# A change to a kernel

A Trainium2 kernel in raw Bass. Each change is traced through the code before it is run; then its result is given, and at the end why.

## The inputs

From the reference program:

~~~python
D_MODEL = 1024
BATCH = 1
SEQ = 256
DEPTH = 2
N_MIXERS = 3
RET_HEADS = 4
RET_QK_DIM = D_MODEL // RET_HEADS
RET_V_DIM = 2 * D_MODEL // RET_HEADS
RET_CHUNK = 256
S5_WIDTH = D_MODEL
S5_GROUP = 16
S5_GROUPS = S5_WIDTH // S5_GROUP
S5_STATE = 64
S5_CHUNK = 1024
S5_DT_MIN = 1e-3
S5_DT_MAX = 1e-1
MOBA_HEADS = 8
MOBA_HEAD_DIM = D_MODEL // MOBA_HEADS
MOBA_BLOCK = 256
MOBA_TOPK = 3
MOBA_Q_CHUNK = 32
D_FF = 3584
N_EXPERTS = 8
TOP_K = 2
MOE_BLOCK = 256
NORM_EPS = 1e-6
NEG_INF = -1e30
kernel_name = 'hybrid_retention_s5_moba_moe_trunk'
~~~

The reference program's inputs, by name, type and shape:

~~~text
x: float32 [1, 256, 1024]
norm_mix: float32 [2, 1024]
norm_ffn: float32 [2, 1024]
norm_final: float32 [1024]
ret_w_in: float32 [1, 1024, 6144]
ret_gn: float32 [1, 2048]
ret_w_out: float32 [1, 2048, 1024]
s5_w_in: float32 [1, 1024, 1024]
s5_a_re: float32 [1, 64, 64]
s5_a_im: float32 [1, 64, 64]
s5_log_step: float32 [1, 64]
s5_b_re: float32 [1, 64, 64, 16]
s5_b_im: float32 [1, 64, 64, 16]
s5_c_re: float32 [1, 64, 16, 64]
s5_c_im: float32 [1, 64, 16, 64]
s5_d: float32 [1, 1024]
s5_w_out: float32 [1, 1024, 2048]
moba_w_in: float32 [0, 1024, 3072]
moba_w_out: float32 [0, 1024, 1024]
ffn_w_gate: float32 [1, 1024, 3584]
ffn_w_up: float32 [1, 1024, 3584]
ffn_w_down: float32 [1, 3584, 1024]
moe_router: float32 [1, 1024, 8]
moe_w_gate: float32 [1, 8, 1024, 3584]
moe_w_up: float32 [1, 8, 1024, 3584]
moe_w_down: float32 [1, 8, 3584, 1024]
~~~

## The kernel

This version passes the check below. Parts that the changes do not touch are left out, as marked.

~~~python
import math
from contextlib import ExitStack
import numpy as np
import concourse.bass as bass
from concourse import mybir
F32 = mybir.dt.float32
F32R = mybir.dt.float32r
I32 = mybir.dt.int32
ALU = mybir.AluOpType
ACT = mybir.ActivationFunctionType
AX_X = mybir.AxisListType.X
P = 128
# ... lines 13 to 32 left out
SLOTS = P
EC = 896
ESTEPS = FF // EC
EFT = EC // P
# ... lines 37 to 53 left out
SMALL_SLOTS = SLOTS // 2
HALF_EC = EC // 2
# ... lines 56 to 58 left out
SMALL_BLOCKS = [(kind, s, part) for s in range(ESTEPS) for kind in ("gate", "up", "down") for part in range(2)]
EXPERT_UNITS = 2 * len(BLOCKS)
START = 16
TURNS = (FIRST, 1, 4, 2, 5, 6, 3, 7)
def small_positions():
    after, k = {}, START
    for stage in range(len(LIGHT) * ESTEPS):
        for at in range(6):
            after[k] = 6 * stage + at
            k += 2 if at in (3, 5) else 1
    return after
SMALL_AFTER = small_positions()
def small_after(k):
    return SMALL_AFTER.get(k)
def block_of(ranks, k):
    return ranks[k // len(BLOCKS)], k % len(BLOCKS)
def unit_of(blocks, i):
    kind, s, part = blocks[i // 2]
    return kind, s, 2 * part + i % 2
def down_tiles(u):
    return (0,) if u == 0 else (2 * u - 1, 2 * u)
def unit_width(kind, u):
    return len(down_tiles(u)) * D if kind == "down" else 2 * EC
def units_in_order(behind):
    order = []
    for k in range(len(WHOLE) * len(BLOCKS)):
        for ranks, at in ((WHOLE, k), (LIGHT, small_after(k - behind))):
            if at is not None:
                q, b = block_of(ranks, at)
                order += [(q, 2 * b), (q, 2 * b + 1)]
    return order
ORDER = units_in_order(1)
USED_ORDER = units_in_order(0)
MOE_END = MOE_U0 + EXPERTS * EXPERT_UNITS
assert len(ORDER) == EXPERTS * EXPERT_UNITS
NUMBER = {of: MOE_U0 + m for m, of in enumerate(ORDER)}
DONE = {NUMBER[of]: MOE_U0 + m + 1 for m, of in enumerate(USED_ORDER)}
def done_at(n):
    return DONE.get(n, n + 1)
def is_whole(n):
    return not MOE_U0 <= n < MOE_END or ORDER[n - MOE_U0][0] in WHOLE
SPLIT_UNITS = [n for n in range(MOE_END + 2 * EXPERT_UNITS) if is_whole(n)]
SPLIT_NUMBER = {n: m for m, n in enumerate(SPLIT_UNITS)}
assert all(is_whole(n) for n in range(MOE_END - RAW, MOE_END))
def splits(n):
    return SPLIT_NUMBER[n] + 1
def split_slot(n):
    return SPLIT_NUMBER[n] % SPLIT
def split_width(n):
    if n < MOE_U0:
        return UNIT
    i = ORDER[n - MOE_U0][1] if n < MOE_END else (n - MOE_END) % EXPERT_UNITS
    kind, s, u = unit_of(BLOCKS, i)
    return unit_width(kind, u)
LENT = 4
S5_OUT_U0 = S5_U0 + S5_IN_UNITS
assert S5_OUT_U0 % RAW == 0 and FFN_UNITS % RAW == 0 and EXPERT_UNITS % RAW == 0
C_IDENT = 0
C_EVEN = C_IDENT + P
C_ODD = C_EVEN + 1
C_EPS = C_ODD + 1
C_ZERO = C_EPS + 1
C_LOW = C_ZERO + 1
# ... lines 122 to 181 left out
def trunk(nc, A, consts, out):
    with ExitStack() as ctx:
# ... lines 184 to 186 left out
        def place(name, shape, dt, offset):
            return nc.alloc_sbuf_tensor_at(name, [P, *shape], dt, offset=base + offset)
# ... lines 189 to 192 left out
        SMALL = 98304 + 4 * C_LOADED
        H_OFF = SMALL + 5120
        resid = place("residual", [TT, D], F32, H_OFF)
        hn = place("normed_rows", [TT, D], F32, H_OFF + 8192)
        xt_hi = place("x_transposed_hi", [KT, SEQ], F32R, H_OFF + 16384)
        xt_lo = place("x_transposed_lo", [KT, SEQ], F32R, H_OFF + 24576)
        K_OFF = H_OFF + 32768
        cos_t = place("cos_table", [QUARTERS, QPAIRS * KEPT], F32, K_OFF)
        sin_t = place("sin_table", [QUARTERS, QPAIRS * KEPT], F32, K_OFF + 8192)
        b_first = place("b_times_abar", [STEP - 1, 2, PAIRS, GROUP_W], F32, K_OFF + 16384)
        b_last = place("b_times_abar_cubed", [1, 2, PAIRS, GROUP_W], F32, 98304 + 4 * C_DECAY)
        b_pow = [[b_first[:, i, j, :, :] if i < STEP - 1 else b_last[:, 0, j, :, :] for j in range(2)] for i in range(STEP)]
        W_OFF = K_OFF + 28672
# ... lines 206 to 226 left out
        p4 = place("param_tmp4", [P], F32, T_OFF + 2560)
        p5 = place("param_tmp5", [P], F32, T_OFF + 3072)
        p6 = place("param_tmp6", [P], F32, T_OFF + 3584)
        u_t = place("u_transposed", [KT, SEQ], F32, H_OFF + 8192)
        c_in = [place(f"c_{part}", [KT, 2, STATES], F32, H_OFF + 8192 + 4096 * j) for j, part in enumerate(("re", "im"))]
        late_tmp = [place(f"c_tmp{i}", [PAIRS, GROUP_W], F32, H_OFF + 8192 + 2048 * i) for i in range(2)]
        c_pow = place("c_times_abar", [STEP, 2, PAIRS, GROUP_W], F32, W_OFF + 24576)
        bt = place("b_transposed", [QKT, 2, STEP, P], F32, W_OFF)
        ct = [place(f"c_padded{i}", [STEP, 2, QKT, P], F32, W_OFF + 8192 + 8192 * i) for i in range(2)]
        b_pad = place("b_padded", [STEP, 2, QPAIRS, 32], F32, 0)
        scan = place("scan", [2, QPAIRS * KEPT], F32, 8192)
        scan_tmp = place("scan_tmp", [QPAIRS * KEPT], F32, 12288)
        turned = place("turned", [QPAIRS * KEPT], F32, 14336)
        states = [place(f"states{i}", [2, QPAIRS * KEPT], F32, 16384 + 4096 * i) for i in range(2)]
        mag_t = [place(f"magnitude_table{i}", [QPAIRS, KEPT], F32, 24576 + 2048 * i) for i in range(2)]
        direct = [place(f"direct{i}", [QKT, STEP - 1, 32], F32, 28672 + 768 * i) for i in range(2)]
        glu_gate = place("glu_gate", [TT, 512], F32, W_OFF + 24576)
        glu_out = place("glu_out", [TT, 512], F32, W_OFF + 28672)
        spare = [place(f"weights_spare{i}", [UNIT], F32, offset)
                 for i, offset in enumerate((W_OFF + 24576, W_OFF + 32768, H_OFF + 16384, H_OFF + 24576))]
        gain_row = place("ffn_gain_row", [D], F32, K_OFF)
        hn_t = place("rows_transposed", [TT, KT, P], F32, K_OFF + 4096)
        xg_hi = place("gathered_hi", [KT, SLOTS], F32R, K_OFF + 12288)
        xg_lo = place("gathered_lo", [KT, SLOTS], F32R, K_OFF + 16384)
        y_rows = place("expert_rows", [D], F32, K_OFF + 20480)
        pick = place("pick", [TT, SLOTS], F32, K_OFF + 24576)
        pick_g = place("pick_gated", [TT, SLOTS], F32, K_OFF + 25600)
        put_g = place("put_gated", [TT, P], F32, K_OFF + 26624)
        y_small = place("small_expert_rows", [512], F32, K_OFF + 4096)
        x_small = place("small_gathered", [KT, SMALL_SLOTS], F32, K_OFF + 6144)
        act_t_small = place("small_act_transposed", [EFT, SMALL_SLOTS], F32, K_OFF + 8192)
        act_small = place("small_act_rows", [HALF_EC], F32, K_OFF + 9984)
        final_gain = place("final_gain_row", [D], F32, H_OFF + 16384)
        slot_rows = place("slot_rows", [D], F32, H_OFF + 20480)
        back = [[place(f"row_back{t}{j}", [D], F32, W_OFF + 24576 + 8192 * t + 4096 * j) for j in range(2)] for t in range(TT)]
        to_slots = nc.dram_tensor("rows_by_slot", (DISPATCH_ROWS, D), F32, kind="Internal").ap()
        from_slots = [nc.dram_tensor(f"results_by_slot{p}", (1 + SLOTS * n, D), F32, kind="Internal").ap()
                      for p, n in enumerate((LAST, EXPERTS))]
        small_at = [SMALL]
        def small(name, shape, dt=F32):
            size = -(-4 * math.prod(shape) // 32) * 32
            small_at[0] += size
            assert small_at[0] <= H_OFF
            return place(name, shape, dt, small_at[0] - size)
        late_at = [K_OFF + 27648]
        def late_small(name, shape, dt=F32):
            size = -(-4 * math.prod(shape) // 32) * 32
            late_at[0] += size
            assert late_at[0] <= W_OFF
            return place(name, shape, dt, late_at[0] - size)
        gains = small("gains", [7 * KT])
        g_gn = gains[:, 4 * KT:6 * KT]
        d_skip = gains[:, 6 * KT:7 * KT]
        ssq = small("sum_of_squares", [TT])
        std = small("std", [TT])
        ssq_half = small("sum_of_squares_half", [2, TT])
        first_mean = small("mean_square_of_first_half", [TT])
        rstd = small("rstd", [TT])
        rstd_sq = small("rstd_squared", [TT])
        rstd_row = small("rstd_of_columns", [SEQ])
        rstd_diag = [place(f"rstd_diagonal{i}", [TT, P], F32, offset) for i, offset in enumerate((W_OFF + 24576, 12288))]
        bn_s = small("bn_stats", [TT, 6])
        bn_a = small("bn_mean_var", [TT, 2])
        hstd = small("head_std", [TT])
# ... lines 291 to 337 left out
        two = small("over_two_experts", [TT, 2])
# ... lines 339 to 341 left out
        PS = ctx.enter_context(nc.psum_tensor("PS", [P, 8, 512], F32))
        ident = cst[:, C_IDENT:C_IDENT + P]
# ... lines 344 to 348 left out
        def flat(rows):
            return rows[:, :, :].rearrange("p t f -> p (t f)")[:, 0:EC]
        def act_tiles(act_t):
            return act_t[:, :, :, :].rearrange("p t f c -> p (t f) c")[:, 0:EFT, :]
# ... lines 353 to 459 left out
        silu_small = sem("small_silu_done")
        mult_small = sem("small_act_rows_done")
# ... lines 462 to 475 left out
        slots_landed = sem("slot_rows_landed")
        y_sent = sem("expert_rows_sent")
        rows_back = sem("rows_back")
        top_done = sem("top_done")
        exp_done = sem("exp_done")
        chosen_done = sem("chosen_done")
        chosen_counted = sem("chosen_counted")
        rank_done = sem("rank_done")
        keys_done = sem("keys_done")
        pick_ready = sem("pick_ready")
        pick_g_ready = sem("pick_gated_ready")
        gathered = sem("gathered")
        xg_hi_ready = sem("gathered_hi_ready")
        xg_lo_ready = sem("gathered_lo_ready")
        put_t_done = sem("put_transposed")
        put_ready = sem("put_ready")
        y0_copied = sem("expert_rows0_copied")
        y1_copied = sem("expert_rows1_copied")
        scattered = sem("scattered")
        scatter_added = sem("scatter_added")
        first_half_done = sem("last_expert_first_half_done")
        sum_ready = sem("sum_of_half_ready")
        squares_done = sem("squares_of_half_done")
        rest_ready = sem("std_of_first_half_ready")
        scaled_ready = sem("gain_applied")
        out0_ready = sem("out0_ready")
        out1_ready = sem("out1_ready")
        stored = sem("output_stored")
        dve_self = sem("vector_self")
        act_self = sem("scalar_self")
        pool_self = sem("gpsimd_self")
        last_halves = [(t, dh) for dh in range(2) for t in range(TT)]
        def half_of(rows, t, dh):
            return rows[:, t, dh * 512:dh * 512 + 512]
        def count(static, e=None, per=0):
            return static if e is None else e * per + static
        def expert_source(w_gate, w_up, w_down, kind, s, u):
            if kind == "down":
                rows = w_down[s * EC:(s + 1) * EC, :].rearrange("(p k) n -> p k n", p=P)
                return rows[:, down_tiles(u)[0]:down_tiles(u)[-1] + 1, :]
            w = w_gate if kind == "gate" else w_up
            return w[2 * u * P:(2 * u + 2) * P, s * EC:(s + 1) * EC].rearrange("(k p) n -> p k n", p=P)
        def ffn_sources(w_gate, w_up, w_down):
            units = []
            for s in range(STEPS + 1):
                if s < STEPS:
                    for w in (w_gate, w_up):
                        for half in range(2):
                            units.append((4, w[half * 512:half * 512 + 512, s * FC:(s + 1) * FC]))
                if s > 0:
                    for half in range(2):
                        r = (s - 1) * FC + half * 256
                        units.append((2, w_down[r:r + 256, :]))
            return units
        def static_sources():
            w_in, w_out = A["ret_w_in"][0], A["ret_w_out"][0]
            units = []
            def head_out(h):
                return [(2, w_out[h * DV + a:h * DV + a + 256, :]) for a in (0, 256)]
            for h in range(HEADS):
                units.append((8, w_in[:, h * DK:(h + 1) * DK]))
                units.append((8, w_in[:, D + h * DK:D + (h + 1) * DK]))
# ... lines 538 to 554 left out
        def _(sp):
# ... lines 556 to 597 left out
            for q in LIGHT:
                unfilled = 1 + q * SLOTS + SMALL_SLOTS
                sp.dma_start(from_slots[0][unfilled:unfilled + SLOTS - SMALL_SLOTS, :],
                             zeros[0:SLOTS - SMALL_SLOTS, :]).then_inc(nothing_landed, 16)
            def first_pass():
                expert = {FIRST: 0}
                for m, (q, i) in enumerate(ORDER):
# ... lines 605 to 631 left out
        def _(pool):
# ... lines 633 to 637 left out
            def tt(o, a, b, op):
                link(nc.gpsimd.tensor_tensor(o, a, b, op))
            def ts(o, a, x, y, op0, op1):
                link(nc.gpsimd.tensor_scalar(o, a, x, y, op0, op1))
            q = slice(0, PAIRS)
# ... lines 643 to 760 left out
            def pad_b(q):
# ... lines 762 to 764 left out
                m = slice(QPAIRS * q, QPAIRS * (q + 1))
                for g, col in enumerate((C_LOW, C_HIGH)):
                    c = slice(GROUP_W * g, GROUP_W * (g + 1))
# ... lines 768 to 822 left out
            ts(room[:, :], is_small[:, :], float(SMALL_SLOTS - SLOTS), float(SLOTS), ALU.mult, ALU.add)
# ... lines 824 to 884 left out
            def send_small(q):
                pool.wait_ge(y_small_copied, LIGHT.index(q) + 1)
                for dh in range(2):
                    pool.dma_start(from_slots[0][1 + q * SLOTS:1 + q * SLOTS + SMALL_SLOTS, dh * 512:dh * 512 + 512],
                                   y_small[dh * SMALL_SLOTS:(dh + 1) * SMALL_SLOTS, :]).then_inc(y_small_sent, 16)
# ... lines 890 to 921 left out
        def _(act):
# ... lines 923 to 972 left out
            def dense():
                for i in range(FFN_UNITS):
                    for s in range(STEPS):
                        f0 = ffn_first(s)
                        if i in (6, 7) and s == 0:
                            act.wait_ge(c_turned, 1)
                            for g in range(2):
                                h = slice(STATES * g, STATES * (g + 1))
# ... lines 981 to 984 left out
                        if i == f0 + 5:
                            act.wait_ge(gate_scaled, s + 1)
                            nc.scalar.activation(gated[:, :, :], gated[:, :, :], ACT.Silu).then_inc(silu_done, 1)
# ... lines 988 to 996 left out
            def expert_work(i, number, s0, e=None):
                if i in silu_at:
# ... lines 999 to 1001 left out
                    nc.scalar.activation(flat(gated), flat(PS[:, 0:2, :]), ACT.Silu).then_inc(silu_done, 1)
                if i in evac_at:
                    s = s0 + evac_at[i]
                    act.wait_ge(act_t_done, count(s + 1 - STEPS, e, ESTEPS))
                    copy(act_tiles(ht_hi[evac_at[i] % 2]), flat(PS[:, 2:4, :]).rearrange("p (f c) -> p f c", f=EFT)).then_inc(act_hi, 1)
# ... lines 1007 to 1016 left out
            q = slice(0, PAIRS)
            nc.scalar.activation(dt[q, :], log_step[q, :], ACT.Exp).then_inc(dt_done, 1)
            def evac_yt(h):
# ... lines 1020 to 1022 left out
                for ft in range(FT):
                    ins = nc.scalar.activation(ht_hi[h // (HEADS - 1)][:, :, ft, :], PS[:, 2:4, ft * P:(ft + 1) * P], ACT.Copy,
                                               scale=g_gn[:, h * FT + ft:h * FT + ft + 1])
                ins.then_inc(yt_hi, 1)
            def gate_silu():
                act.wait_ge(rstd_done, 1)
                for t in range(TT):
                    ins = nc.scalar.activation(gated[:, t, :], PS[:, t, :], ACT.Silu, scale=rstd[:, t:t + 1])
# ... lines 1031 to 1085 left out
            def pad_c(q):
# ... lines 1087 to 1090 left out
                for g in range(2):
                    h = slice(STATES * g, STATES * (g + 1))
# ... lines 1093 to 1102 left out
            def magnitudes(q):
                c = slice(QPAIRS * q, QPAIRS * (q + 1))
# ... lines 1105 to 1110 left out
            def gelu(q):
                act.wait_ge(sy_added, q + 1)
                k = slice(2 * q, 2 * q + 2)
                nc.scalar.activation(u_t[:, k, :], u_t[:, k, :], ACT.Gelu_apprx_tanh).then_inc(gelu_done, 1)
            def gelu_hi(q):
                act.wait_ge(gelu_done, q + 1)
                act.wait_ge(used, S5_OUT_U0)
                k = slice(2 * q, 2 * q + 2)
# ... lines 1119 to 1173 left out
                nc.scalar.activation(r_exp[:, t, :], logit[:, t, :], ACT.Exp, bias=neg_top[:, t:t + 1]).then_inc(exp_done, 1)
            for half, (there, ready) in enumerate(((half_gathered, half_hi_ready), (gathered, xg_hi_ready))):
                act.wait_ge(there, 1)
                for kt in range(4 * half, 4 * half + 4):
                    ins = nc.scalar.activation(xg_hi[:, kt, :], PS[:, 2 + half, kt % 4 * P:(kt % 4 + 1) * P], ACT.Copy,
                                               scale=gains[:, 3 * KT + kt:3 * KT + kt + 1])
                ins.then_inc(ready, 1)
            split_hi(MOE_U0 + 2)
            def gather_hi(g):
                act.wait_ge(gathered, g)
                copy(xg_hi[:, :, :], PS[:, 0:2, :].rearrange("p a (b c) -> p (a b) c", c=SLOTS)).then_inc(xg_hi_ready, 1)
            def y_out(done, n_sent, e=None):
                act.wait_ge(used, count(done, e, EXPERT_UNITS))
                if n_sent is not None:
                    act.wait_ge(y_sent, count(16 * n_sent, e, 16))
                copy(y_rows[:, 0:512], PS[:, 4, :]).then_inc(y0_copied, 1)
            def last_y_out():
                act.wait_ge(first_half_done, 1)
                act.wait_ge(y_sent, 16 * (len(WHOLE) - 1))
                copy(y_rows[:, 0:512], PS[:, 4, :]).then_inc(y0_copied, 1)
            def gather_small(q):
                act.wait_ge(gathered, 1 + TURNS.index(q))
                copy(x_small[:, :, :], PS[:, 6, :].rearrange("p (b c) -> p b c", c=SMALL_SLOTS)).then_inc(x_small_ready, 1)
            def after_small(j):
                q, b = block_of(LIGHT, j)
                kind, s, part = SMALL_BLOCKS[b]
                done = ESTEPS * LIGHT.index(q) + s
                if kind == "gate" and part:
                    act.wait_ge(used, done_at(NUMBER[q, 2 * b + 1]))
                    if done:
                        act.wait_ge(turned_small, done)
                    nc.scalar.activation(act_small[:, :], PS[:, 6, 0:HALF_EC], ACT.Silu).then_inc(silu_small, 1)
                elif kind == "down" and s == ESTEPS - 1:
                    if part == 0 and q < LIGHT[-1]:
                        gather_small(q + 1)
                    elif part:
                        act.wait_ge(used, done_at(NUMBER[q, EXPERT_UNITS - 1]))
                        if q > LIGHT[0]:
                            act.wait_ge(y_small_sent, 32 * LIGHT.index(q))
                        copy(y_small[:, :], PS[:, 7, :]).then_inc(y_small_copied, 1)
            def after_small_turn(j):
                q, b = block_of(LIGHT, j)
                kind, s, part = SMALL_BLOCKS[b]
                if kind == "up" and part:
                    act.wait_ge(turned_small, ESTEPS * LIGHT.index(q) + s + 1)
                    copy(act_t_small[:, :, :], PS[:, 6, 0:HALF_EC].rearrange("p (f c) -> p f c", f=EFT)).then_inc(act_small_ready, 1)
            def first_pass():
                for at, q in enumerate(WHOLE):
                    number = lambda i: NUMBER[q, i]
                    for i in range(EXPERT_UNITS):
                        l = EXPERT_UNITS * at + i
                        expert_work(i, number, STEPS + ESTEPS * at)
                        if i == 2 and at:
                            y_out(done_at(NUMBER[WHOLE[at - 1], EXPERT_UNITS - 1]), at - 1 if at > 1 else None)
                        if i == EXPERT_UNITS - 2 and q != LAST:
                            gather_hi(1 + TURNS.index(WHOLE[at + 1]))
                        elif i == EXPERT_UNITS - 2:
                            act.wait_ge(put_t_done, 1)
                            copy(put_g[:, :, :], PS[:, 0, 0:2 * P].rearrange("p (a b) -> p a b", a=2)).then_inc(put_ready, 1)
                        if l == 2 * START:
                            gather_small(LIGHT[0])
                        j = small_after((l - 6) // 2) if l % 2 == 0 else None
                        if j is not None:
# ... lines 1237 to 1285 left out
        def _(dve):
# ... lines 1287 to 1291 left out
            def tt(o, a, b, op):
                return nc.vector.tensor_tensor(o, a, b, op)
# ... lines 1294 to 1298 left out
            def norm_rows():
# ... lines 1300 to 1305 left out
                for t in range(TT):
                    nc.vector.tensor_scalar(act_rows[:, t, 0:P], ident, rstd[:, t:t + 1], None, ALU.mult)
                tt(rstd_sq[:, :], rstd[:, :], rstd[:, :], ALU.mult).then_inc(rstd_sq_ready, 1)
            def norm_later(i, n):
# ... lines 1310 to 1319 left out
                for t in range(TT):
                    ins = nc.vector.tensor_scalar(rstd_diag[i - 1][:, t, :], ident, rstd[:, t:t + 1], None, ALU.mult)
# ... lines 1322 to 1369 left out
            def expert_work(i, number, s0, e=None):
# ... lines 1371 to 1377 left out
                if i in evac_at:
# ... lines 1379 to 1381 left out
                    tt(act_tiles(ht_lo[b]), flat(PS[:, 2:4, :]).rearrange("p (f c) -> p f c", f=EFT),
# ... lines 1383 to 1421 left out
            def evac_yt(h):
                dve.wait_ge(yt_hi, h + 1)
                for ft in range(FT):
                    ins = nc.vector.scalar_tensor_tensor(
                        out=ht_lo[h // (HEADS - 1)][:, :, ft, :], in0=PS[:, 2:4, ft * P:(ft + 1) * P], scalar=g_gn[:, h * FT + ft:h * FT + ft + 1],
                        in1=ht_hi[h // (HEADS - 1)][:, :, ft, :].bitcast(F32), op0=ALU.mult, op1=ALU.subtract)
                    if ft % 2:
# ... lines 1429 to 1479 left out
            def gelu_lo(q):
                k = slice(2 * q, 2 * q + 2)
# ... lines 1482 to 1625 left out
                link(nc.vector.tensor_scalar(most[:, :], most[:, :], 0.5, None, ALU.is_gt))
                nc.vector.tensor_copy(over[:, :], most[:, :]).then_inc(keys_done, 1)
                dve.wait_ge(keys_done, 1)
            def gather_lo(g):
                dve.wait_ge(xg_hi_ready, g)
                tt(xg_lo[:, :, :], PS[:, 0:2, :].rearrange("p a (b c) -> p (a b) c", c=SLOTS), xg_hi[:, :, :].bitcast(F32),
                   ALU.subtract).then_inc(xg_lo_ready, 1)
            def add_scattered(i):
                t, dh = last_halves[i]
                dve.wait_ge(scattered, i + 1)
                return tt(half_of(resid, t, dh), half_of(resid, t, dh), PS[:, 2 + 4 * t + dh, :], ALU.add)
            def add_back(p, t, j):
                dve.wait_ge(rows_back, 64 * (p + 1))
                dve.wait_ge(shares_ready, 1)
                link(nc.vector.scalar_tensor_tensor(out=resid[:, t, :], in0=back[t][j][:, :], scalar=share[:, j, t:t + 1],
                                                    in1=resid[:, t, :], op0=ALU.mult, op1=ALU.add))
            def y_out(done, n_sent, e=None):
                dve.wait_ge(used, count(done, e, EXPERT_UNITS))
                if n_sent is not None:
                    dve.wait_ge(y_sent, count(16 * n_sent, e, 16))
                nc.vector.tensor_copy(y_rows[:, 512:1024], PS[:, 5, :]).then_inc(y1_copied, 1)
            def last_y_out():
                dve.wait_ge(used, MOE_END)
                dve.wait_ge(y_sent, 16 * (len(WHOLE) - 1))
                nc.vector.tensor_copy(y_rows[:, 512:1024], PS[:, 5, :]).then_inc(y1_copied, 1)
            def after_small(j):
                q, b = block_of(LIGHT, j)
                kind, s, part = SMALL_BLOCKS[b]
                if kind == "up" and part:
                    dve.wait_ge(silu_small, ESTEPS * LIGHT.index(q) + s + 1)
                    dve.wait_ge(used, done_at(NUMBER[q, 2 * b + 1]))
                    tt(act_small[:, :], act_small[:, :], PS[:, 6, 0:HALF_EC], ALU.mult).then_inc(mult_small, 1)
            def first_pass():
                for at, q in enumerate(WHOLE):
                    number = lambda i: NUMBER[q, i]
                    for i in range(EXPERT_UNITS):
                        l = EXPERT_UNITS * at + i
                        expert_work(i, number, STEPS + ESTEPS * at)
                        if i == 2 and at:
                            y_out(done_at(NUMBER[WHOLE[at - 1], EXPERT_UNITS - 1]), at - 1 if at > 1 else None)
                        if i == 9 and at == 0:
                            gate_weights()
                        if i == 24 and at == 0:
                            overflow()
                        if i == EXPERT_UNITS - 2 and q != LAST:
                            gather_lo(at + 2)
                        if i == 10 and q == LAST:
                            dve.wait_ge(shares_ready, 1)
                            for t in range(TT):
                                ins = nc.vector.tensor_scalar(pick_g[:, t, :], iota, last_key[:, t:t + 1], last_gate[:, t:t + 1],
                                                              ALU.is_equal, ALU.mult)
                            ins.then_inc(pick_g_ready, 1)
                        if q == LAST and i in (36, 38, 40, 42):
                            add_back(0, (i - 36) // 4, (i - 36) // 2 % 2)
                        j = small_after((l - 4) // 2) if l % 2 == 0 else None
                        if j is not None:
                            after_small(j)
                        if at or i >= AHEAD:
                            split_lo(number(i))
            def second_pass():
                gather_lo(len(WHOLE) + 1)
                for i in range(AHEAD):
                    split_lo(MOE_END + i)
# ... lines 1689 to 1734 left out
        def _(pe):
            def mm(o, l, r, start, stop):
                return nc.tensor.matmul(o, l, r, start=start, stop=stop)
            def split_ready(n, e=None):
                pe.wait_ge(lo_ready, count(splits(n), e, EXPERT_UNITS))
            def product3(o, l_hi, l_lo, r_hi, r_lo, start, stop):
                mm(o, l_hi, r_hi, start, False)
                mm(o, l_hi, r_lo, False, False)
                return mm(o, l_lo, r_hi, False, stop)
            def rows_unit(n, half, banks, x_hi, x_lo, norm_i=None):
# ... lines 1745 to 1747 left out
                for k in range(4):
                    kt = 4 * half + k
                    x_ready(norm_i, kt)
                    for t, bank in enumerate(banks):
                        cols = slice(t * P, (t + 1) * P)
# ... lines 1753 to 1755 left out
            def cols_unit(n, bank, norm_i=None, between=None):
# ... lines 1757 to 1759 left out
                for j in range(2):
# ... lines 1761 to 1763 left out
                    for kt in range(KT):
                        if j == 0:
                            x_ready(norm_i, kt)
                        c = slice(j * P, (j + 1) * P)
                        mm(o, hi[:, kt, c], xt_hi[:, kt, :], kt == 0, False)
                        mm(o, hi[:, kt, c], xt_lo[:, kt, :], False, False)
                        ins = mm(o, lo[:, kt, c], xt_hi[:, kt, :], False, kt == KT - 1)
                ins.then_inc(used, 1)
            def expert_columns(n, u, bank, e):
                split_ready(n, e)
                w_parts = [w[:, split_slot(n), 0:2 * EC].rearrange("p (k n) -> p k n", k=2) for w in (w_hi, w_lo)]
                for k in range(2):
                    kt = 2 * u + k
                    for b, c in enumerate((slice(0, 512), slice(512, EC))):
# ... lines 1778 to 1781 left out
            def expert_rows(n, s, u, e, by_half=False):
# ... lines 1783 to 1789 left out
                for at, (k, dh) in enumerate(order):
                    ft = tiles[k]
                    c = slice(dh * 512, dh * 512 + 512)
                    ins = product3(PS[:, out_bank(0, dh), :], a_hi[:, ft, :], a_lo[:, ft, :], hi[:, k, c], lo[:, k, c],
                                   s == 0 and ft == 0, s == ESTEPS - 1 and ft == EFT - 1)
# ... lines 1795 to 1797 left out
            def closing_unit(n, a_hi, a_lo):
# ... lines 1799 to 1801 left out
                for t, dh, done in ((0, 0, None), (0, 1, part_done), (1, 0, part_done), (1, 1, used)):
                    c = slice(dh * 512, dh * 512 + 512)
# ... lines 1804 to 1808 left out
            def out_block(n, k, ft, a_hi, a_lo):
                hi = w_hi[:, split_slot(n), :].rearrange("p (k n) -> p k n", k=2)
                lo = w_lo[:, split_slot(n), :].rearrange("p (k n) -> p k n", k=2)
                for t in range(TT):
                    for dh in range(2):
                        c = slice(dh * 512, dh * 512 + 512)
                        ins = product3(PS[:, out_bank(t, dh), :], a_hi[:, t, ft, :], a_lo[:, t, ft, :],
                                       hi[:, k, c], lo[:, k, c], False, False)
                return ins
            def out_unit(n, half, tts, a_hi, a_lo, first, last):
# ... lines 1819 to 1821 left out
                for k in range(2):
                    ft = 2 * half + k
                    for t in range(tts):
                        for dh in range(2):
                            c = slice(dh * 512, dh * 512 + 512)
                            ins = product3(PS[:, out_bank(t, dh), :], a_hi[:, t, ft, :], a_lo[:, t, ft, :],
                                           hi[:, k, c], lo[:, k, c], first and ft == 0, last and ft == FT - 1)
                ins.then_inc(used, 1)
            def plain_x():
                for t in range(TT):
                    pe.wait_ge(x_landed[t], 16)
                    for kt in range(KT):
                        c = kt % 2 * SEQ + t * P
                        ins = nc.tensor.transpose(PS[:, kt // 2, c:c + P], resid[:, t, kt * P:(kt + 1) * P], ident)
                        if t and kt % 2:
                            ins.then_inc(xt_done, 1)
            def plain(i):
                for t, (ready, n) in enumerate(((sum0_ready, i), (resid_ready, i))):
                    pe.wait_ge(ready, n)
                    for kt in range(KT):
                        c = kt % 2 * SEQ + t * P
                        ins = nc.tensor.transpose(PS[:, kt // 2, c:c + P], resid[:, t, kt * P:(kt + 1) * P], ident)
                        if t and kt % 2:
                            ins.then_inc(xt_done, 1)
            def rstd_to_columns(i, bank):
                pe.wait_ge(diag_ready, i)
                for t in range(TT):
                    ins = mm(PS[:, bank, t * P:(t + 1) * P], ones, rstd_diag[i - 1][:, t, :], True, True)
# ... lines 1850 to 1853 left out
            def turn_rows(banks):
                for t, bank in enumerate(banks):
                    for ft in range(FT):
                        ins = nc.tensor.transpose(PS[:, bank, ft * P:(ft + 1) * P],
                                                  act_rows[:, t, ft * P:(ft + 1) * P], ident)
                return ins
            def f_cols_unit(n, half, first_bank, norm_i=None):
# ... lines 1861 to 1863 left out
                for k in range(4):
                    kt = 4 * half + k
                    x_ready(norm_i, kt)
                    for ft in range(FT):
                        c = slice(ft * P, (ft + 1) * P)
                        o = PS[:, first_bank + ft // 2, ft % 2 * SEQ:(ft % 2 + 1) * SEQ]
                        mm(o, hi[:, k, c], xt_hi[:, kt, :], kt == 0 and ft % 2 == 0, False)
                        mm(o, hi[:, k, c], xt_lo[:, kt, :], False, False)
                        ins = mm(o, lo[:, k, c], xt_hi[:, kt, :], False, kt == KT - 1 and ft % 2 == 1)
                ins.then_inc(used, 1)
            def turn_c():
                pe.wait_ge(cin_landed, 64)
                for j, rows in enumerate(c_in):
                    for k in range(KT):
                        ins = nc.tensor.transpose(PS[:, 4 + 2 * j + k // 4, k % 4 * P:(k % 4 + 1) * P],
                                                  rows[:, k, :, :].rearrange("p g s -> p (g s)"), ident)
# ... lines 1880 to 1907 left out
            def expert_block(b, number, s0, e=None, half0=None, n_out=0, turn_next=None, ends=False, between=None):
                kind, s, part = BLOCKS[b]
                n = [number(2 * b + i) for i in range(2)]
                def turn(s):
                    pe.wait_ge(mult_done, count(s0 + s + 1, e, ESTEPS))
                    act = flat(act_rows)
                    for ft in range(EFT):
                        ins = nc.tensor.transpose(flat(PS[:, 2:4, :])[:, ft * P:(ft + 1) * P], act[:, ft:EC:EFT], ident)
                    ins.then_inc(act_t_done, 1)
                if kind == "gate" and part == 0:
                    pe.wait_ge(silu_done, count(s0 + s, e, ESTEPS))
                if kind == "gate" and part and s == 0 and half0:
                    half0()
                if kind == "gate" and part and s == 1:
                    turn(0)
                if kind == "up" and part == 0:
                    pe.wait_ge(act_lo, count(s0 + s, e, ESTEPS))
                if kind == "down" and part and s < ESTEPS - 1:
                    turn(s + 1)
                if kind == "down" and part == 0:
                    if s == 0 and n_out is not None:
                        pe.wait_ge(y0_copied, count(n_out, e, 1))
                        pe.wait_ge(y1_copied, count(n_out, e, 1))
                    if s == ESTEPS - 1:
                        pe.wait_ge(silu_done, count(s0 + ESTEPS, e, ESTEPS))
                        turn_next()
                    pe.wait_ge(act_lo, count(s0 + s + 1, e, ESTEPS))
                for i in range(2):
                    u = 2 * part + i
                    if i and between:
                        between()
                    if kind == "down":
                        expert_rows(n[i], s, u, e, ends and s == ESTEPS - 1 and u == 3)
                    else:
                        expert_columns(n[i], u, 0 if kind == "gate" else 2, e)
            small_tile = [slice(SMALL_SLOTS * h, SMALL_SLOTS * (h + 1)) for h in range(2)]
            def turn_small(j):
                q, b = block_of(LIGHT, j)
                kind, s, part = SMALL_BLOCKS[b]
                if kind == "up" and part:
                    pe.wait_ge(mult_small, ESTEPS * LIGHT.index(q) + s + 1)
                    for ft in range(EFT):
                        for t in small_tile:
                            ins = mm(PS[t, 6, ft * SMALL_SLOTS:(ft + 1) * SMALL_SLOTS], act_small[t, ft:HALF_EC:EFT], ident[t, t],
                                     True, True)
                    ins.then_inc(turned_small, 1)
            def small_block(j):
                q, b = block_of(LIGHT, j)
                kind, s, part = SMALL_BLOCKS[b]
                done = ESTEPS * LIGHT.index(q) + s
                if kind == "gate" and part == 0 and s == 0:
                    pe.wait_ge(x_small_ready, LIGHT.index(q) + 1)
                if kind == "up" and part == 0:
                    pe.wait_ge(silu_small, done + 1)
                if kind == "down" and part == 0:
                    pe.wait_ge(act_small_ready, done + 1)
                    if s == 0 and q > LIGHT[0]:
                        pe.wait_ge(y_small_copied, LIGHT.index(q))
                    if s == ESTEPS - 1 and q < LIGHT[-1]:
                        turn_small_slots(q + 1)
                for i in range(2):
                    u = 2 * part + i
                    n = NUMBER[q, 2 * b + i]
                    r = ring_number(n, None)
                    pe.wait_ge(landed[r % RAW], 16 * times_landed(r))
                    if kind == "down":
                        w = raw_unit(n)[:, 0:unit_width(kind, u)].rearrange("p (k n) -> p k n", n=D)
                        for k, ft in enumerate(down_tiles(u)):
                            for dh in range(2):
                                ins = mm(PS[small_tile[dh], 7, :], act_t_small[:, ft, :], w[:, k, dh * 512:dh * 512 + 512],
                                         s == 0 and ft == 0, s == ESTEPS - 1 and ft == EFT - 1)
                    else:
                        w = raw_unit(n)[:, 0:2 * EC].rearrange("p (k n) -> p k n", k=2)
                        for k in range(2):
                            kt = 2 * u + k
                            for h in range(2):
                                ins = mm(PS[small_tile[h], 6, 0:HALF_EC], x_small[:, kt, :], w[:, k, h * HALF_EC:(h + 1) * HALF_EC],
                                         kt == 0, kt == KT - 1)
                    ins.then_inc(used, 1)
            def idle_work(n, bank):
                for _ in range(n):
                    mm(PS[:, bank, 0:P], ident, ident, True, True)
            pe.wait_ge(cleared, 2)
            for _ in range(6):
                mm(PS[:, 5, 0:P], act_rows[:, 0, SEQ:SEQ + P], act_rows[:, 0, SEQ:SEQ + P], True, True)
# ... lines 1993 to 2004 left out
            def first_unit():
                hi = w_hi[:, 0, :].rearrange("p (k n) -> p k n", k=KT)
                lo = w_lo[:, 0, :].rearrange("p (k n) -> p k n", k=KT)
                for half in range(2):
# ... lines 2009 to 2012 left out
                    for j in range(2):
                        o = PS[:, 0, j * SEQ:(j + 1) * SEQ]
                        c = slice(j * P, (j + 1) * P)
                        for kt in range(4 * half, 4 * half + 4):
                            x_ready(0, kt)
                            mm(o, hi[:, kt, c], xt_hi[:, kt, :], kt == 0 and j == 0, False)
                            mm(o, hi[:, kt, c], xt_lo[:, kt, :], False, False)
                            ins = mm(o, lo[:, kt, c], xt_hi[:, kt, :], False, kt == KT - 1 and j == 1)
# ... lines 2021 to 2029 left out
            for h in range(HEADS):
# ... lines 2031 to 2040 left out
                if h == 0:
                    pe.wait_ge(rstd_sq_ready, 1)
                    pe.wait_ge(c2_landed, 16)
                    for t in range(TT):
                        ins = mm(PS[:, 6, t * P:(t + 1) * P], ones, act_rows[:, t, 0:P], True, True)
# ... lines 2046 to 2055 left out
                for dt_i in range(2):
                    mm(PS[:, 2, 0:SEQ], qk_t[:, 1, dt_i, 0:P], qk_t[:, 0, dt_i, :], dt_i == 0, dt_i == 1)
                for dt_i in range(2):
                    ins = mm(PS[:, 2, SEQ:SEQ + P], qk_t[:, 1, dt_i, P:SEQ], qk_t[:, 0, dt_i, P:SEQ], dt_i == 0, dt_i == 1)
# ... lines 2060 to 2067 left out
                mm(PS[:, 3, :], scores[:, 0:P], v_rows[:, 0, :], True, True)
                mm(PS[:, 2, :], scores[:, P:SEQ], v_rows[:, 0, :], True, False)
                mm(PS[:, 2, :], scores[:, SEQ:SEQ + P], v_rows[:, 1, :], False, True).then_inc(y_done, 1)
# ... lines 2071 to 2090 left out
            def turn_b(q, a, bank):
                pe.wait_ge(b_ready, 4 * q + 4)
                for j in range(2):
                    for i in range(STEP):
                        ins = nc.tensor.transpose(PS[:, bank + j, i * P:(i + 1) * P],
                                                  b_pad[:, i, j, 4 * a:4 * a + 4, :].rearrange("p m n -> p (m n)"), ident)
# ... lines 2097 to 2101 left out
            def strip(i):
                return slice(32 * i, 32 * i + 32)
            def direct_terms(q):
# ... lines 2105 to 2107 left out
                for a in range(QKT):
                    for i in range(STEP - 1):
                        for j in range(2):
                            for s in range(4):
                                c = TERMS + (a * (STEP - 1) + i) * 32
                                o = PS[strip(s), 3, c:c + 32]
                                ins = mm(o, b_pad[:, 0, j, 4 * a + s, :], ct[q % 2][:, i, j, a, strip(s)], j == 0, j == 1)
                ins.then_inc(direct_done, 1)
            def s5_in(q):
                pe.wait_ge(u_copied, q + 1)
                pe.wait_ge(direct_ready, q + 1)
                for a in range(QKT):
                    pe.wait_ge(bt_copied, 2 * q + a + 1)
                    k = QKT * q + a
                    for j in range(2):
                        for i in range(STEP):
                            for s in range(4):
# ... lines 2125 to 2127 left out
                                ins = mm(o, bt[strip(s), a, j, i, :], u, i == 0, i == STEP - 1)
                ins.then_inc(bu_done, 1)
            def s5_out(q):
# ... lines 2131 to 2134 left out
                for a in range(QKT):
                    for i in range(STEP - 1):
                        for s in range(4):
                            mm(y[strip(s), a, i + 1:STEP, :], direct[q % 2][strip(s), a, i, :], u[strip(s), a, 1:STEP - i, :],
                               a == 0 and i == 0, False)
                for j in range(2):
# ... lines 2141 to 2146 left out
                    for a in range(QKT):
                        for l in range(STEP):
                            for s in range(4):
                                c = (4 * a + s) * KEPT
                                ins = mm(y[strip(s), a, l, :], ct[q % 2][:, l, j, a, strip(s)], states[q % 2][:, j, c:c + KEPT],
                                         False, a == QKT - 1 and l == STEP - 1 and j == 1)
                ins.then_inc(sy_done, 1)
            def last_part(n):
# ... lines 2155 to 2157 left out
                for t, done in enumerate((glu0_done, used)):
                    cols = slice(t * P, (t + 1) * P)
# ... lines 2160 to 2193 left out
            for t, (sum_ready, n) in enumerate(((resid0_ready, 1), (resid_ready, 3))):
                pe.wait_ge(sum_ready, n)
                for kt in range(KT):
                    ins = nc.tensor.transpose(PS[:, 2 * t + kt // 4, kt % 4 * P:(kt % 4 + 1) * P],
                                              resid[:, t, kt * P:(kt + 1) * P], ident)
# ... lines 2199 to 2201 left out
            for t in range(TT):
# ... lines 2203 to 2205 left out
                for kt in range(KT):
                    for i in range(4):
                        tokens = slice(32 * i, 32 * i + 32)
                        ins = mm(PS[tokens, 6, t * EXPERTS:(t + 1) * EXPERTS], hn_t[:, t, kt, tokens], router[:, kt, :],
# ... lines 2210 to 2215 left out
            mm(PS[:, 6, 32:32 + EXPERTS], tri, chosen[:, 0, :], True, True)
            mm(PS[:, 6, 40:40 + EXPERTS], ones, chosen[:, 0, :], True, False)
            mm(PS[:, 6, 40:40 + EXPERTS], tri, chosen[:, 1, :], False, True)
            mm(PS[:, 6, 64:64 + EXPERTS], ones, chosen[:, 0, :], True, False)
            mm(PS[:, 6, 64:64 + EXPERTS], ones, chosen[:, 1, :], False, True).then_inc(rank_done, 1)
# ... lines 2221 to 2223 left out
            def gather_first():
                pe.wait_ge(pick_ready, 1)
                for half, there in enumerate((half_gathered, gathered)):
                    for kt in range(4 * half, 4 * half + 4):
                        for t in range(TT):
                            ins = mm(turned(kt), resid[:, t, kt * P:(kt + 1) * P], pick[:, t, :], t == 0, t == TT - 1)
                    ins.then_inc(there, 1)
            def turn_landed(n, e=None):
                pe.wait_ge(slots_landed, count(n, e, 16))
                for kt in range(KT):
                    ins = nc.tensor.transpose(PS[:, kt // 4, kt % 4 * P:(kt % 4 + 1) * P], slot_rows[:, kt * P:(kt + 1) * P], ident)
                ins.then_inc(gathered, 1)
            def turn_small_slots(q):
                pe.wait_ge(slots_landed, 16 * TURNS.index(q))
                for kt in range(KT):
                    ins = nc.tensor.transpose(PS[:, 6, kt * SMALL_SLOTS:(kt + 1) * SMALL_SLOTS],
                                              slot_rows[0:SMALL_SLOTS, kt * P:(kt + 1) * P], ident[0:SMALL_SLOTS, 0:SMALL_SLOTS])
                ins.then_inc(gathered, 1)
            def scatter():
# ... lines 2243 to 2245 left out
                for t, dh in last_halves:
                    if dh and t == 0:
                        pe.wait_ge(y1_copied, len(WHOLE))
                    mm(PS[:, 2 + 4 * t + dh, :], put_g[:, t, :], y_rows[:, dh * 512:dh * 512 + 512],
# ... lines 2250 to 2252 left out
            def put_back():
                pe.wait_ge(pick_g_ready, 1)
                for t in range(TT):
                    ins = nc.tensor.transpose(PS[:, 0, t * P:(t + 1) * P], pick_g[:, t, :], ident)
# ... lines 2257 to 2311 left out
~~~

## The check

Each version is built for the chip and then run in the instruction-level simulator with its race detector on. The run must end, and the outputs must be finite and agree with the reference within bounds. A version can fail by a data race, a semaphore race, a deadlock, NaN or inf, wrong values, a read of memory that it has not written, or a refusal by the build. The simulator fills memory that was never written with NaN and refuses most reads of bytes that still belong to an earlier tile. The race detector takes semaphore waits and drains, with what follows from them, as order. Queue order serves between TensorE's matmuls and transposes, except in the row-tile case below; on another engine it does not order a compute instruction's write after an earlier compute instruction's read, whatever the distance. It also counts as data races, when nothing orders them, two engines on one PSUM bank and 32-partition quadrant, reads included; two matmuls from different row tiles of one tiling mode into one bank and quadrant; and two Pool instructions in which different Q7 cores both read or both write the same 16 partitions, the cores being counted from each operand's start partition. A wait on an engine's compute instruction covers its earlier compute instructions. Most reads of SBUF or PSUM bytes last written under another tensor's name are refused, padding included.

## Change 1, to the kernel above

~~~diff
--- before.py
+++ after.py
@@ -255,7 +255,7 @@
         y_small = place("small_expert_rows", [512], F32, K_OFF + 4096)
         x_small = place("small_gathered", [KT, SMALL_SLOTS], F32, K_OFF + 6144)
         act_t_small = place("small_act_transposed", [EFT, SMALL_SLOTS], F32, K_OFF + 8192)
-        act_small = place("small_act_rows", [HALF_EC], F32, K_OFF + 9984)
+        act_small = place("small_act_rows", [EC], F32, H_OFF + 24576)
         final_gain = place("final_gain_row", [D], F32, H_OFF + 16384)
         slot_rows = place("slot_rows", [D], F32, H_OFF + 20480)
         back = [[place(f"row_back{t}{j}", [D], F32, W_OFF + 24576 + 8192 * t + 4096 * j) for j in range(2)] for t in range(TT)]
@@ -504,6 +504,7 @@
         dve_self = sem("vector_self")
         act_self = sem("scalar_self")
         pool_self = sem("gpsimd_self")
+        small_halves = [(slice(SMALL_SLOTS * h, SMALL_SLOTS * (h + 1)), slice(HALF_EC * h, HALF_EC * (h + 1))) for h in range(2)]
         last_halves = [(t, dh) for dh in range(2) for t in range(TT)]
         def half_of(rows, t, dh):
             return rows[:, t, dh * 512:dh * 512 + 512]
@@ -1202,7 +1203,9 @@
                     act.wait_ge(used, done_at(NUMBER[q, 2 * b + 1]))
                     if done:
                         act.wait_ge(turned_small, done)
-                    nc.scalar.activation(act_small[:, :], PS[:, 6, 0:HALF_EC], ACT.Silu).then_inc(silu_small, 1)
+                    for t, c in small_halves:
+                        ins = nc.scalar.activation(act_small[t, c], PS[t, 6, 0:HALF_EC], ACT.Silu)
+                    ins.then_inc(silu_small, 1)
                 elif kind == "down" and s == ESTEPS - 1:
                     if part == 0 and q < LIGHT[-1]:
                         gather_small(q + 1)
@@ -1654,7 +1657,9 @@
                 if kind == "up" and part:
                     dve.wait_ge(silu_small, ESTEPS * LIGHT.index(q) + s + 1)
                     dve.wait_ge(used, done_at(NUMBER[q, 2 * b + 1]))
-                    tt(act_small[:, :], act_small[:, :], PS[:, 6, 0:HALF_EC], ALU.mult).then_inc(mult_small, 1)
+                    for t, c in small_halves:
+                        ins = tt(act_small[t, c], act_small[t, c], PS[t, 6, 0:HALF_EC], ALU.mult)
+                    ins.then_inc(mult_small, 1)
             def first_pass():
                 for at, q in enumerate(WHOLE):
                     number = lambda i: NUMBER[q, i]
@@ -1946,10 +1951,11 @@
                 kind, s, part = SMALL_BLOCKS[b]
                 if kind == "up" and part:
                     pe.wait_ge(mult_small, ESTEPS * LIGHT.index(q) + s + 1)
+                    low, high = small_tile
                     for ft in range(EFT):
-                        for t in small_tile:
-                            ins = mm(PS[t, 6, ft * SMALL_SLOTS:(ft + 1) * SMALL_SLOTS], act_small[t, ft:HALF_EC:EFT], ident[t, t],
-                                     True, True)
+                        c = slice(ft * SMALL_SLOTS, (ft + 1) * SMALL_SLOTS)
+                        nc.tensor.transpose(PS[:, 6, c], act_small[high, ft:EC:EFT], ident[high, high])
+                        ins = nc.tensor.transpose(PS[low, 6, c], act_small[low, ft:HALF_EC:EFT], ident[low, low])
                     ins.then_inc(turned_small, 1)
             def small_block(j):
                 q, b = block_of(LIGHT, j)
~~~

### Trace

1. The diff, hunk by hunk.
- `act_small` changes from `[HALF_EC]` = 448 floats (1792 bytes) at `K_OFF + 9984` to `[EC]` = 896 floats (3584 bytes) at `H_OFF + 24576`.
- `small_halves` is new: partitions 0:64 with columns 0:448, and partitions 64:128 with columns 448:896.
- ACT `after_small`: one Silu becomes two, from PS bank 6, with the increment of `silu_small` on the second.
- DVE `after_small`: one multiply becomes two, with the increment of `mult_small` on the second.
- PE `turn_small`: per `ft`, two 64x64 matmuls become one transpose of 64 partitions by 128 columns into all of `PS[:, 6, c]`, then one of 64 by 64 into `PS[low, 6, c]`.

2. Placement. The bytes are H_OFF+24576 to H_OFF+28160. `slot_rows` runs from 20480 to 24576 and `final_gain` from 16384 to 20480, so neither touches them. K_OFF is H_OFF+32768, so the end is clear of the K region. Two other names cover the bytes: `xt_lo` (`[KT, SEQ]`, 8192 bytes from 24576) and `weights_spare3`, also at `H_OFF + 24576`. Is either still live when the light experts run? The expert units take `xg_hi`/`xg_lo` and not `xt_lo`. The ring lines that say when the spare slots are last filled are left out, so liveness of `weights_spare3` remains open. What is settled is that earlier contents there belong to other names, and that `act_small` owns only what it writes itself.

3. ACT writes. For `t` = 0:64, `act_small[0:64, 0:448]` comes from `PS[0:64, 6, 0:448]`. For `t` = 64:128, `act_small[64:128, 448:896]` comes from `PS[64:128, 6, 0:448]`. Shapes are 64 by 448 on both sides and the starts (0 and 64) are quadrant starts. The gate matmuls put half h in `PS[small_tile[h], 6, 0:HALF_EC]`, so the data is the right half. Does one increment on the second cover the first? A wait on an engine's compute instruction covers its earlier compute instructions. At the second stage `turned_small >= 1` orders the rewrite after the PE's reads. This hunk is sound on its own.

4. DVE writes. `dve.wait_ge(silu_small, ...)` orders the reads after both Silus, and `used` orders the PSUM read after the up matmuls. Each multiply works in place on exactly the block that ACT wrote, one SBUF and one PSUM input, which is legal. The second multiply touches partitions 64:128 only, so nothing passes between the two. `mult_small` on the second covers both.

5. Which parts of the buffer are written at all? After the first gate and up, the written blocks are (partitions 0:64, columns 0:448) and (partitions 64:128, columns 448:896). The two other blocks, (0:64, 448:896) and (64:128, 0:448), have no writer in any printed line, and the diff adds no memset.

6. PE, `ft` = 0: `nc.tensor.transpose(PS[:, 6, c], act_small[high, ft:EC:EFT], ident[high, high])`. The slice 0:896:7 gives columns 0, 7, ..., 889, which is 128 columns; the output is 128 partitions by 64 columns and the identity 64 by 64, so the shapes agree. Output partition j takes column 7j. For j = 64 to 127 that is 448 to 889, written by step 3. For j = 0 to 63 it is columns 0 to 441 on partitions 64:128, which step 5 found without a writer.

7. Does the later low transpose rescue this? It writes `PS[low, 6, c]` from `act_small[low, 0:448:7]`, 64 columns, all written, so the wrong upper part of the PSUM result is replaced. The numbers would come out right: partition j < 64 holds column ft+7j of the low half, partition j >= 64 that of the high half, the same layout as before. Replacing the output does not undo the read, though. Those SBUF bytes were last written as `xt_lo` or `weights_spare3`, or never as `act_small`, and the check refuses most such reads. The wide read happens at the very first `turn_small`, `ft` = 0, expert `LIGHT[0]`, stage 0. Middle `ft` = 3 reads columns 3 to 444 in the same empty block, and `ft` = 6 reads 6 to 447.

8. Row tiles. The high transpose has contraction partitions 64:128, the low one 0:64, so they are different row tiles, and both write bank 6, quadrants 0 and 1. In the old lines the high matmul wrote quadrants 2 and 3 only. The Trainium skill's PSUM page states that two TensorE writes from different row tiles into one bank and quadrant collide, and that software must order them; queue order does not. Nothing stands between the two here. Whether the detector takes them as one tiling mode is less sure: one is 64 rows by 128 columns, the other 64 by 64. The overwrite of `PS[low, 6, c]` also depends on an order across row tiles. This is a second possible fault, but it needs the second instruction, after the read of step 6 has already occurred.

9. Flags and the reader. The transposes write without accumulation and every output column is overwritten for both halves, so has-written bits do no harm. `turned_small` sits on the last low transpose; ACT reads `PS[:, 6, 0:HALF_EC]` after it. Matmuls complete in program order, so the increment is late enough as far as the earlier ones go.

10. Weighing. The first fault met is the read of `act_small[64:128, 0:448:7]`, unwritten under this name, certain on every schedule that reaches the first small turn. Behind it ranks the PSUM write pair across row tiles, possible as a data race, and then the open question of `weights_spare3`. The build has no plain reason to refuse the operands. The forecast is a refused read of memory that holds another tensor's data.

Verdict before the run: it reads memory that it has not written, or goes out of bounds (chance of passing: 4 in 100).

### Result

The version failed with a data race.

~~~text
PsumBankConflict: PSUM bank conflict (core 0): PE WRITE(PS) and the earlier PE WRITE(PS) both use PSUM bank 6, partitions 0-31, and nothing orders them: the earlier instruction is PE instruction #4711 and engine PE is only synchronized with PE instructions through #4704. PSUM collision: two Tensor Engine matmuls from different row tiles (stationary operands at SBUF partitions 64 and 0, tiling mode 64x128) write the same PSUM bank quadrant (partitions 0-127 and 0-63) without ordering. The PE array runs different row tiles of one tiling mode concurrently; on trn2 this is NRT error 1004 (PSUM_COLLISION) at 4 or more fp32 columns per matmul and silently wrong sums at 1-2 columns.
Prior Instruction I-12249 :  PE Matmult wait:S[small_act_rows_done]>=1 out=[dt.float32@PS_set+3072:[[4096, 128], [1, 64]]] in=[dt.float32@constants_52_set+100928:[[1576, 64], [1, 64]], dt.float32@small_act_rows_122_set+57344:[[896, 64], [7, 128]]] start_tensor_calc=True stop_tensor_calc=True is_transpose=True tile_size=(64, 128) tile_position=(64, 0) 
Current Instruction I-12250 :  PE Matmult out=[dt.float32@PS_set+3072:[[4096, 64], [1, 64]]] in=[dt.float32@constants_52_set:[[1576, 64], [1, 64]], dt.float32@small_act_rows_122_set:[[896, 64], [7, 64]]] start_tensor_calc=True stop_tensor_calc=True is_transpose=True tile_size=(64, 64) tile_position=(0, 0) 
~~~

## Trying a fix

Step 8 found it: I-12249 (tile 64x128, position (64, 0)) and I-12250 (position (0, 0)) are its pair at `ft` = 0, offset 3072 being bank 6. The repair must keep the high output in `PS[high, 6, c]`; taking only columns `HALF_EC + ft:EC:EFT` also cures step 6.

~~~diff
--- before.py
+++ after.py
@@ -1955,5 +1955,5 @@
                     for ft in range(EFT):
                         c = slice(ft * SMALL_SLOTS, (ft + 1) * SMALL_SLOTS)
-                        nc.tensor.transpose(PS[:, 6, c], act_small[high, ft:EC:EFT], ident[high, high])
+                        nc.tensor.transpose(PS[high, 6, c], act_small[high, HALF_EC + ft:EC:EFT], ident[high, high])
                         ins = nc.tensor.transpose(PS[low, 6, c], act_small[low, ft:HALF_EC:EFT], ident[low, low])
                     ins.then_inc(turned_small, 1)
~~~

Columns 448 + ft + 7i give 64 columns, all written by the second Silu and multiply, and land on partitions 64 to 127. The low transpose keeps 0 to 63, so the row tiles share no quadrant, as in the passing kernel. No count changes. Two risks remain: a transpose may be refused at tile position (64, 64), where only a matmul stood before, and left-out lines may still use the bytes at `H_OFF + 24576`. Chance of passing: 83 in 100.

The patched version was refused by the build.

~~~text
DOES NOT COMPILE: (Matmult: I-12249)Source Kernel "kernel:"File "kernel.py",line 1957 [INTERNAL_ERROR] [NCC_IBIR151] PSUM partition on transpose matrix multiplication outputs must be 0, got partition 64 instead!
[cut]
~~~

### A second try, on top of the first

The first try named the right fault, but its patch fell short: the build refused it, so the run does not test the collision cure. I-12249 is the high transpose, moved to `PS[high, 6, c]`, which starts at partition 64; the message, printed cut, says that a transpose output must start at partition 0. With both halves as transposes, both outputs would start there, on shared quadrants from row tiles 64 and 0, the collision again. The float32 matmul that stood here is free of that rule: the passing kernel wrote `PS[64:128, 6, ...]` with `mm` against `ident[t, t]`. So the high half needs `mm` over its 64 written columns. The low transpose, the new buffer and its two column blocks can stay.

~~~diff
--- before.py
+++ after.py
@@ -1955,5 +1955,5 @@
                     for ft in range(EFT):
                         c = slice(ft * SMALL_SLOTS, (ft + 1) * SMALL_SLOTS)
-                        nc.tensor.transpose(PS[high, 6, c], act_small[high, HALF_EC + ft:EC:EFT], ident[high, high])
+                        mm(PS[high, 6, c], act_small[high, HALF_EC + ft:EC:EFT], ident[high, high], True, True)
                         ins = nc.tensor.transpose(PS[low, 6, c], act_small[low, ft:HALF_EC:EFT], ident[low, low])
                     ins.then_inc(turned_small, 1)
~~~

The high matmul has the shapes and tile position (64, 64) of the passing kernel's, and its identity product yields the same turned values on partitions 64 to 127. The low transpose starts at partition 0, so the named rule holds, and the quadrants are disjoint. `turned_small` still follows both halves. What remains open is a low transpose beside a matmul in another row tile, and a left-out use of the bytes at `H_OFF + 24576`. Chance of passing: 87 in 100.

The patched version passed the check.

The run confirms that `mm` may write `PS[high, 6, c]` beside the low transpose, and it answers both open risks of the forecast as far as the check reaches; the patched version was not run on a chip. The patch cures the collision by disjoint quadrants and adds no order. The first try's "must" was too strong: a semaphore wait between the two writes would also have removed the collision, and two transposes that both start at partition 0 collide in one bank only where nothing orders them. The patch gives up the high half's wide transpose for a matmul like the passing kernel's, and keeps the low transpose, the new buffer and its two column blocks. The second column block had put the high half on output partitions 64 to 127 of the wide transpose, and it no longer serves that end. The wide read itself was made in the failed run, by I-12249, which reported no refusal of it.

## Why change 1 failed

The deciding rule stands in the check's terms and on the Trainium skill's PSUM page: TensorE queue order does not serve between different row tiles of one tiling mode that share a bank and quadrant. Before the change each row tile wrote only its own two quadrants. A chip would be harmed too: that page measured error 1004 for such pairs within one tiling mode at 4 or more columns, and each write here has 64.

The trace in hindsight. Step 8 had the right pair, bank and quadrants, and the right reason. Step 10 then ranked it as only possible, behind the read of `act_small[64:128, 0:448:7]`, called "certain on every schedule".

The doubt over the tiling mode was left standing, and the operands start at partitions 64 and 0, with no wait between the two lines. That should have put the conflict at least level with the read. The message counts both as tiling mode 64x128.

Step 7's "The numbers would come out right" was also too sure: it needs the low transpose's write to land after the high one's, and nothing ordered the two.

The certainty given to the read in steps 7 and 10 was not borne out. Step 5 found no printed writer for that block, but the result names the instruction that makes this read only as the prior one and reports no refusal; the message does not show why. The slice arithmetic in step 6 (448 to 889, and 0 to 441) recounts correctly. The patched version no longer reads that block, so its pass cannot settle the point.

To carry over. For any two TensorE writes, transposes included, compare the stationary operands' start partitions and the written banks and quadrants, above all where one is widened over the other's output. Different row tiles of one tiling mode on the same bank and quadrant need an order such as a semaphore wait, or else separate banks or quadrants, since TensorE queue order does not cover them.
